# Rework of the start-up loads: bias table and convolution-weight loads and the convolution-weight transpose moved into the first layer's row loop, and the bias-row product moved later in it

A Trainium2 kernel in Tile, reviewed for correctness before it was run.

## The reference

~~~python
import math
import jax, jax.numpy as jnp
from jax import lax
import numpy as np
D_MODEL = 1024
BATCH = 1
SEQ = 256
DEPTH = 2
HEAD_DIM = 64
N_ATT_HEADS = 8
ATT_WIDTH = N_ATT_HEADS * HEAD_DIM
N_CONV_GROUPS = 8
CONV_WIDTH = 512
MIX_WIDTH = ATT_WIDTH + CONV_WIDTH
IN_COLS = 4 * ATT_WIDTH + 4 * CONV_WIDTH
CONV_K = 3
DILATED_CONFIGS = ((128, 1), (512, 4), (2048, 16))
NUM_BUCKETS = 32
MAX_DISTANCE = 1024
Q_BLOCK = 128
EPS = 1e-6
kernel_name = "hymba_dilated_attn_shortconv_encoder"
def rms_norm(x, g):
    xf = x.astype(jnp.float32)
    y = xf * lax.rsqrt(jnp.mean(xf * xf, axis=-1, keepdims=True) + EPS)
    return (y * g.astype(jnp.float32)).astype(x.dtype)
def dilated_offsets(window, dilation):
    half = window // (2 * dilation)
    return jnp.arange(-half, half + 1, dtype=jnp.int32) * dilation
def t5_bucket(rel):
    nb = NUM_BUCKETS // 2
    max_exact = nb // 2
    ret = jnp.where(rel > 0, nb, 0)
    n = jnp.abs(rel)
    nf = jnp.maximum(n, 1).astype(jnp.float32)
    large = max_exact + (jnp.log(nf / max_exact) / math.log(MAX_DISTANCE / max_exact)
                         * (nb - max_exact)).astype(jnp.int32)
    large = jnp.minimum(large, nb - 1)
    return ret + jnp.where(n < max_exact, n, large)
def dilated_attention(q, k, v, rel_bias):
    B, S, H, hd = q.shape
    qf = (q.astype(jnp.float32) * (hd ** -0.5)).transpose(0, 2, 1, 3)
    kf = k.astype(jnp.float32).transpose(0, 2, 1, 3)
    vf = v.astype(jnp.float32).transpose(0, 2, 1, 3)
    offsets = [dilated_offsets(w, d) for (w, d) in DILATED_CONFIGS]
    biases = [rel_bias.astype(jnp.float32)[t5_bucket(o)].T for o in offsets]
    def block(n):
        start = n * Q_BLOCK
        qb = lax.dynamic_slice_in_dim(qf, start, Q_BLOCK, axis=2)
        pos = start + jnp.arange(Q_BLOCK, dtype=jnp.int32)
        lses, outs = [], []
        for off, bias in zip(offsets, biases):
            idx = pos[:, None] + off[None, :]
            valid = (idx >= 0) & (idx < S)
            idx = jnp.clip(idx, 0, S - 1)
            kg = jnp.take(kf, idx, axis=2)
            vg = jnp.take(vf, idx, axis=2)
            s = jnp.einsum('bhqd,bhqmd->bhqm', qb, kg) + bias[None, :, None, :]
            s = jnp.where(valid[None, None], s, -jnp.inf)
            lse = jax.nn.logsumexp(s, axis=-1)
            p = jnp.exp(s - lse[..., None])
            outs.append(jnp.einsum('bhqm,bhqmd->bhqd', p, vg))
            lses.append(lse)
        w = jax.nn.softmax(jnp.stack(lses, axis=0), axis=0)
        return jnp.sum(w[..., None] * jnp.stack(outs, axis=0), axis=0)
    o = lax.map(block, jnp.arange(S // Q_BLOCK, dtype=jnp.int32))
    return o.transpose(1, 0, 3, 2, 4).reshape(B, S, H * hd)
def short_conv(z, w):
    zp = jnp.pad(z, ((0, 0), (1, 1), (0, 0)))
    return zp[:, :-2] * w[0] + zp[:, 1:-1] * w[1] + zp[:, 2:] * w[2]
def setup_inputs(seed: int = 0) -> dict:
    key = jax.random.key(seed)
    ks = jax.random.split(key, 10)
    f32 = jnp.float32
    x = jax.random.normal(ks[0], (BATCH, SEQ, D_MODEL), f32)
    c = jax.random.normal(ks[1], (BATCH, D_MODEL), f32)
    w_ada = jax.random.normal(ks[2], (DEPTH, D_MODEL, 3 * D_MODEL), f32) * (0.5 * D_MODEL ** -0.5)
    b_ada = jax.random.normal(ks[3], (DEPTH, 3 * D_MODEL), f32) * 0.02
    pre_norm_g = 1.0 + 0.05 * jax.random.normal(ks[4], (DEPTH, D_MODEL), f32)
    w_in = jax.random.normal(ks[5], (DEPTH, D_MODEL, IN_COLS), f32) * (D_MODEL ** -0.5)
    conv_w = jax.random.normal(ks[6], (DEPTH, CONV_K, CONV_WIDTH), f32) * (CONV_K ** -0.5)
    rel_bias = jax.random.normal(ks[7], (NUM_BUCKETS, N_ATT_HEADS), f32) * 0.5
    w_out = jax.random.normal(ks[8], (DEPTH, MIX_WIDTH, D_MODEL), f32) * (MIX_WIDTH ** -0.5)
    post_norm_g = 1.0 + 0.05 * jax.random.normal(ks[9], (DEPTH, D_MODEL), f32)
    return {"x": x, "c": c, "w_ada": w_ada, "b_ada": b_ada, "pre_norm_g": pre_norm_g,
            "w_in": w_in, "conv_w": conv_w, "rel_bias": rel_bias, "w_out": w_out,
            "post_norm_g": post_norm_g}
def reference(x, c, w_ada, b_ada, pre_norm_g, w_in, conv_w, rel_bias, w_out, post_norm_g):
    B, S, _ = x.shape
    A, Cw = ATT_WIDTH, CONV_WIDTH
    c_act = jax.nn.silu(c)
    for l in range(DEPTH):
        mod = c_act @ w_ada[l] + b_ada[l]
        shift, scale, gate = jnp.split(mod, 3, axis=-1)
        h = rms_norm(x, pre_norm_g[l]) * (1.0 + scale[:, None, :]) + shift[:, None, :]
        proj = h @ w_in[l]
        q = proj[..., 0:A].reshape(B, S, N_ATT_HEADS, HEAD_DIM)
        k = proj[..., A:2 * A].reshape(B, S, N_ATT_HEADS, HEAD_DIM)
        v = proj[..., 2 * A:3 * A].reshape(B, S, N_ATT_HEADS, HEAD_DIM)
        g_att = proj[..., 3 * A:4 * A]
        o0 = 4 * A
        u = proj[..., o0:o0 + Cw]
        b_gate = proj[..., o0 + Cw:o0 + 2 * Cw]
        c_gate = proj[..., o0 + 2 * Cw:o0 + 3 * Cw]
        g_conv = proj[..., o0 + 3 * Cw:o0 + 4 * Cw]
        att = dilated_attention(q, k, v, rel_bias).astype(h.dtype) * jax.nn.silu(g_att)
        cnv = b_gate * short_conv(c_gate * u, conv_w[l]) * jax.nn.silu(g_conv)
        mix = jnp.concatenate([att, cnv], axis=-1) @ w_out[l]
        x = x + gate[:, None, :] * rms_norm(mix, post_norm_g[l])
    return x
_drawn_inputs = setup_inputs
def setup_inputs(seed=0):
    import zlib
    import numpy as np
    out = dict(_drawn_inputs(seed))
    spreads = {}
    factors = {}
    for name, (base, spread) in spreads.items():
        noise = np.random.default_rng([zlib.crc32(name.encode()), seed]).standard_normal(out[name].shape)
        drawn = base * np.exp(spread * noise) if base else spread * noise
        out[name] = __import__('jax').numpy.asarray(drawn.astype(out[name].dtype))
    for name, factor in factors.items():
        out[name] = (out[name] * factor).astype(out[name].dtype)
    return out
~~~

## The kernel before

This version passed the check below.

~~~python
import math
from contextlib import ExitStack
import numpy as np
import concourse.bass as bass
import concourse.tile as tile
from concourse import mybir
from concourse._compat import with_exitstack
F32 = mybir.dt.float32
F32R = mybir.dt.float32r
AF = mybir.ActivationFunctionType
ALU = mybir.AluOpType
P = 128
S = 256
D = 1024
KC = D // P
DEPTH = 2
HD = 64
NH = 8
AW = NH * HD
CW = 512
IN_COLS = 4 * AW + 4 * CW
EPS = 1e-6
NB = 32
MAXD = 1024
CONFIGS = ((128, 1), (512, 4), (2048, 16))
MASKED = -1e30
NT = S // P
WC = 256
GATE_AT = ((0, 3), (None, 1))
ROWS_AT = (6, 5)
MODS_AT = (1, 2, 4, 5)
HEAD_AT = ((2, 2, 3, 4, 5, 6, 6, 7), (0, 0, 1, 2, 3, 4, 5, 6))
LAST_SPLIT = (2, 0, 1, 3)
LAST_ORDER = "v store q0 k0 q1 k1 g"
OUT_K = (4, 6, 0, 2)
ROW_ORDER = "q0 q1 sums k0 cols k1 g v"
FIRST_ORDER = "qk sums bias cols lead g v"
MANUAL = {mybir.EngineType.PE, mybir.EngineType.Activation, mybir.EngineType.DVE}
LAST = ((0, 512, 1024), (0, 512, 768, 1024))
HEAT = (4, 4, 2, 2)
LEAD = (2, 1, 1, 1, 1, 0, 0, 0)
def bucket_rows():
    rel = np.arange(-(S - 1), S)[::-1]
    nb = NB // 2
    ex = nb // 2
    n = np.abs(rel)
    nf = np.maximum(n, 1).astype(np.float32)
    large = ex + (np.log(nf / np.float32(ex)) / np.float32(math.log(MAXD / ex)) * np.float32(nb - ex)).astype(np.int32)
    large = np.minimum(large, nb - 1)
    b = np.where(rel > 0, nb, 0) + np.where(n < ex, n, large)
    count = np.zeros(rel.shape, np.int64)
    for w, d in CONFIGS:
        count += (n % d == 0) & (n <= (w // (2 * d)) * d)
    rows = np.zeros((NB + 1, 2 * S), np.float32)
    rows[b, np.arange(rel.size)] = 1.0
    rows[NB, : rel.size] = np.where(count > 0, np.log(np.maximum(count, 1)), MASKED)
    return rows
@with_exitstack
def encoder_kernel(ctx, tc, x, c, w_ada, b_ada, pre_g, w_in, conv_w, rel_bias, w_out, post_g, rows, out):
    nc = tc.nc
    const = ctx.enter_context(tc.tile_pool(name="const", bufs=1))
    wp = ctx.enter_context(tc.tile_pool(name="wp", bufs=6))
    act = ctx.enter_context(tc.tile_pool(name="act", bufs=1))
    work = ctx.enter_context(tc.tile_pool(name="work", bufs=2))
    small = ctx.enter_context(tc.tile_pool(name="small", bufs=2))
    pm = ctx.enter_context(tc.tile_pool(name="pm", bufs=5, space=bass.MemoryType.PSUM))
    ps = ctx.enter_context(tc.tile_pool(name="ps", bufs=3, space=bass.MemoryType.PSUM))
    dram = ctx.enter_context(tc.tile_pool(name="dram", bufs=1, space=bass.MemoryType.DRAM))
    warm = const.tile([P, 1], F32, name="warm")
    nc.vector.memset(warm, 0.0)
    nc.scalar.activation(warm, warm, AF.Silu)
    ident = const.tile([P, P], F32, name="ident")
    nc.gpsimd.memset(ident, 1.0)
    nc.gpsimd.affine_select(ident, ident, pattern=[[1, P]], base=0, channel_multiplier=-1,
                            compare_op=ALU.is_equal, fill=0.0)
    neg_half = const.tile([P, 1], F32, name="neg_half")
    nc.gpsimd.memset(neg_half, -0.5)
    x_sb = act.tile([P, NT, D], F32, name="x_sb")
    x_v = x[0].rearrange("(t p) d -> p t d", p=P)
    for t in range(NT):
        nc.sync.dma_start(x_sb[:, t], x_v[:, t])
    vec = [work.tile([n, P], F32, name=f"vec{n}", tag="junk", bufs=3) for n in (8, 88)]
    nc.scalar.dma_start(vec[0], c[0].rearrange("(r p) -> r p", p=P))
    nc.scalar.dma_start(vec[1][0:48], b_ada.rearrange("l (r p) -> (l r) p", p=P))
    nc.gpsimd.dma_start(vec[1][48:64], pre_g.rearrange("l (r p) -> (l r) p", p=P))
    nc.gpsimd.dma_start(vec[1][64:88], conv_w.rearrange("l t (r p) -> (l t r) p", p=P))
    rb = const.tile([NB + 1, NH], F32, name="rb")
    nc.vector.memset(rb[NB:NB + 1], 1.0)
    nc.gpsimd.dma_start(rb[0:NB], rel_bias)
    rw = work.tile([NB + 1, 2 * S], F32, name="rw", tag="junk", bufs=3)
    nc.gpsimd.dma_start(rw, rows)
    pair = const.tile([P, 2], F32, name="pair")
    nc.vector.memset(pair, 0.0)
    for j in range(4):
        nc.vector.memset(pair[32 * j:32 * j + 1, j % 2:j % 2 + 1], 1.0)
    zeros = act.tile([P, WC], F32, name="zeros", tag="z")
    nc.vector.memset(zeros, 0.0)
    ones = const.tile([P, 32], F32, name="ones")
    nc.vector.memset(ones, 1.0)
    vt = const.tile([P, 96], F32, name="vt")
    c_rep = const.tile([P, KC, 32], F32, name="c_rep")
    scale1 = const.tile([P, DEPTH, KC], F32, name="scale1")
    def vectors(v, o):
        n = v.shape[0]
        vt_ps = ps.tile([P, n], F32, name="ps")
        nc.tensor.transpose(vt_ps, v, ident[:n, :n])
        nc.vector.tensor_copy(vt[:, o:o + n], vt_ps)
    u = const.tile([P, NH, 3 * P], F32, name="u")
    def bias_rows():
        t_ps = ps.tile([NH, 2 * S], F32, name="ps")
        nc.tensor.matmul(t_ps, rb, rw, start=True, stop=True)
        return t_ps
    def store_bias(t_ps):
        t_sb = work.tile([NH, 2 * S], F32, name="t_sb", tag="junk", bufs=3)
        nc.scalar.copy(t_sb, t_ps)
        t_dr = dram.tile([NH, 2 * S], F32, name="t_dr")
        nc.gpsimd.dma_start(t_dr, t_sb)
        return t_dr
    def load_bias(t_dr):
        src = t_dr[:]
        nc.sync.dma_start(u, bass.AP(tensor=src.tensor, offset=src.offset, ap=[[1, P], [2 * S, NH], [1, 3 * P]]))
    def split(raw, shape, parts=None):
        hi, lo = parts or [wp.tile(shape, F32R, name=n, bufs=6) for n in ("hi", "lo")]
        nc.scalar.copy(hi, raw)
        nc.vector.tensor_sub(lo, raw, hi.bitcast(F32))
        return hi, lo
    def load_cols(l, c0):
        raw = wp.tile([P, KC, WC], F32, name="raw")
        nc.sync.dma_start(raw, w_in[l].rearrange("(k p) n -> p k n", p=P)[:, :, c0:c0 + WC])
        return [split(raw[:, :, m * P:(m + 1) * P], [P, KC, P]) for m in range(2)]
    def load_behind(l, c0):
        with tc.issue_after(mod_act.ins), tc.issue_after(mod_dve.ins):
            return load_cols(l, c0)
    def load_raw(l, c0):
        raw = wp.tile([P, KC, WC], F32, name="raw")
        nc.sync.dma_start(raw, w_in[l].rearrange("(k p) n -> p k n", p=P)[:, :, c0:c0 + WC])
        return raw
    def split_part(raw, i):
        return split(raw[:, 4 * i:4 * i + 4, :], [P, 4, WC])
    def load_out(l, k0):
        raw = wp.tile([P, 2, D], F32, name="raw")
        nc.sync.dma_start(raw, w_out[l].rearrange("(k p) n -> p k n", p=P)[:, k0:k0 + 2, :])
        return [split(raw[:, i, :], [P, D]) for i in range(2)]
    def load_ada(l, c0, n):
        raw = wp.tile([P, KC, n], F32, name="raw")
        nc.sync.dma_start(raw, w_ada[l].rearrange("(k p) n -> p k n", p=P)[:, :, c0:c0 + n])
        return raw
    def sumsq(src, junk=None):
        if junk is None:
            junk = work.tile(list(src.shape), F32, name="junk", tag="junk", bufs=3)
        ms = small.tile([P, 1], F32, name="ms", bufs=6)
        nc.scalar.activation(junk, src, AF.Square, scale=1.0 / math.sqrt(D), accum_out=ms)
        return ms
    def rstd_of(*halves):
        me = small.tile([P, 1], F32, name="ms_eps", bufs=4)
        nc.gpsimd.tensor_scalar_add(me, halves[0], EPS)
        for part in halves[1:]:
            part_sum = small.tile([P, 1], F32, name="me", bufs=4)
            nc.gpsimd.tensor_add(part_sum, me, part)
            me = part_sum
        r = small.tile([P, 1], F32, name="rstd", bufs=4)
        last_rstd[0] = nc.gpsimd.tensor_tensor(r, me, neg_half, op=ALU.pow)
        return r
    last_rstd = [None]
    def x_rstd(t, tags=None):
        if tags:
            sq = act.tile([P, D], F32, name=f"sq{t}", tag=tags[t])
            sq = [sq[:, 0:512], sq[:, 512:]]
        else:
            sq = [work.tile([P, 512], F32, name="junk", tag="junk", bufs=3) for _ in range(2)]
        m0 = sumsq(x_sb[:, t, 0:512], sq[0])
        m1 = small.tile([P, 1], F32, name="ms", bufs=6)
        nc.vector.tensor_tensor_reduce(sq[1], x_sb[:, t, 512:], x_sb[:, t, 512:], scale=1.0 / D,
                                       scalar=EPS, op0=ALU.mult, op1=ALU.add, accum_out=m1)
        me = small.tile([P, 1], F32, name="me", bufs=4)
        nc.gpsimd.tensor_add(me, m0, m1)
        r = small.tile([P, 1], F32, name="rstd", bufs=4)
        last_rstd[0] = nc.gpsimd.tensor_tensor(r, me, neg_half, op=ALU.pow)
        return r
    def xhat(t, ms):
        r = rstd_of(*ms)
        xh = work.tile([P, D], F32, name="xhat", tag="row", bufs=2)
        nc.vector.tensor_scalar_mul(xh, x_sb[:, t], r)
        return xh
    hT_hi = act.tile([P, KC, S], F32R, name="hT_hi")
    hT_lo = act.tile([P, KC, S], F32R, name="hT_lo")
    mods = {l: (const.tile([P, KC], F32, name=f"A{l}"), const.tile([P, KC], F32, name=f"B{l}")) for l in range(DEPTH)}
    def modulate(l, src, ks, cols, on_dve=False):
        A, B = mods[l]
        h = work.tile([P, ks.stop - ks.start, cols.stop - cols.start], F32, name="h", bufs=2)
        for i, k in enumerate(range(ks.start, ks.stop)):
            to = h[:, i] if not on_dve else hT_hi[:, k, cols]
            on_act = nc.scalar.activation(to, src[:, i], AF.Identity, scale=A[:, k:k + 1], bias=B[:, k:k + 1])
            if on_dve:
                nc.vector.tensor_scalar(h[:, i], src[:, i], A[:, k:k + 1], B[:, k:k + 1], op0=ALU.mult, op1=ALU.add)
        if not on_dve:
            nc.vector.tensor_copy(hT_hi[:, ks, cols], h)
        return on_act, nc.vector.tensor_sub(hT_lo[:, ks, cols], h, hT_hi[:, ks, cols].bitcast(F32))
    def mm3(o, a, b, first, last, **kw):
        ah, al = a
        bh, bl = b
        nc.tensor.matmul(o, ah, bh, start=first, stop=False, **kw)
        nc.tensor.matmul(o, ah, bl, start=False, stop=False, **kw)
        return nc.tensor.matmul(o, al, bh, start=False, stop=last, **kw)
    def proj_T(l, c0, w=None, pool=pm):
        o = pool.tile([P, 2, S], F32, name="pm" if pool is pm else "ps")
        for m, (wh, wl) in enumerate(w or load_cols(l, c0)):
            for k in range(KC):
                mm3(o[:, m, :], (wh[:, k, :], wl[:, k, :]), (hT_hi[:, k], hT_lo[:, k]), k == 0, k == KC - 1)
        return o
    def ada_load(l, k0, n):
        if n > 1:
            return [load_ada(l, base + k0 * P, n * P) for base in (0, D)]
        raw = wp.tile([P, 2, KC, n * P], F32, name="raw")
        for t in range(2):
            nc.sync.dma_start(raw[:, t], w_ada[l].rearrange("(k p) n -> p k n", p=P)[:, :, t * D + k0 * P:t * D + (k0 + n) * P])
        return [raw[:, t] for t in range(2)]
    def set_mods(l, k0, cols):
        n = cols.shape[-1]
        A, B = [m[:, k0:k0 + n] for m in mods[l]]
        if n == 1:
            shift, gain = vt[:, 8 + 24 * l + k0:9 + 24 * l + k0], vt[:, 56 + 8 * l + k0:57 + 8 * l + k0]
            nc.vector.tensor_scalar(A, cols[:, 1], scale1[:, l, k0:k0 + 1], gain, op0=ALU.add, op1=ALU.mult)
            nc.vector.tensor_scalar_add(B, cols[:, 0], shift)
            return
        nc.vector.tensor_add(A, cols[:, 1], scale1[:, l, k0:k0 + n])
        nc.vector.tensor_mul(A, A, vt[:, 56 + 8 * l + k0:56 + 8 * l + k0 + n])
        nc.vector.tensor_add(B, cols[:, 0], vt[:, 8 + 24 * l + k0:8 + 24 * l + k0 + n])
    def vector_sums(raws, pool, tag):
        for kk in range(KC // 2):
            for kh in range(2):
                k = kk + kh * (KC // 2)
                for raw in raws:
                    if kk == 0:
                        nc.vector.tensor_scalar_mul(raw[:, k], raw[:, k], c_rep[:, k, 0:1])
                    else:
                        nc.vector.scalar_tensor_tensor(raw[:, k], raw[:, k], c_rep[:, k, 0:1], raw[:, k - 1],
                                                       op0=ALU.mult, op1=ALU.add)
        g_ps = pool.tile([P, raws[0].shape[-1]], F32, name=tag)
        for kh in range(2):
            for t in range(2):
                j = 2 * kh + t
                nc.tensor.matmul(g_ps[32 * j:32 * j + 32, :], ones, raws[t][:, (kh + 1) * (KC // 2) - 1, :], start=True, stop=True)
        return take_sums(g_ps)
    def add_sums(g_ps, raws, steps):
        for kk in steps:
            for kh in range(2):
                for t in range(2):
                    j = 2 * kh + t
                    nc.tensor.matmul(g_ps[32 * j:32 * j + 32, :], c_rep[:, kk + kh * (KC // 2), :],
                                     raws[t][:, kk + kh * (KC // 2), :], start=kk == 0, stop=kk == KC // 2 - 1)
    def take_sums(g_ps, copy=nc.scalar.copy):
        acc = work.tile(list(g_ps.shape), F32, name="acc", bufs=5)
        copy(acc, g_ps)
        return acc
    def sums(raws, pool, tag, copy=nc.scalar.copy):
        g_ps = pool.tile([P, raws[0].shape[-1]], F32, name=tag)
        add_sums(g_ps, raws, range(KC // 2))
        return take_sums(g_ps, copy)
    def columns(acc, pool, tag):
        n = acc.shape[-1] // P
        col_ps = pool.tile([P, 2, n], F32, name=tag)
        for b in range(n):
            nc.tensor.matmul(col_ps[:, :, b], acc[:, b * P:(b + 1) * P], pair, start=True, stop=True)
        return col_ps
    gg = {}
    def gate_rows(l, accs):
        row_ps = pm.tile([2, 2, WC], F32, name="pm")
        for q in range(2):
            nc.tensor.matmul(row_ps[:, q], pair, accs[q], start=True, stop=True)
        b_row, g_row = [work.tile([2, 2, WC], F32, name=n, tag="junk", bufs=3) for n in ("b_row", "g_row")]
        nc.gpsimd.dma_start(b_row, b_ada[l, 2 * D:3 * D].rearrange("(h q n) -> h q n", h=2, q=2))
        nc.gpsimd.dma_start(g_row, post_g[l].rearrange("(h q n) -> h q n", h=2, q=2))
        nc.vector.tensor_add(b_row, row_ps, b_row)
        nc.vector.tensor_mul(b_row, b_row, g_row)
        r_dr = dram.tile([2, 2, WC], F32, name=f"r_dr{l}")
        nc.gpsimd.dma_start(r_dr, b_row)
        gg[l] = const.tile([P, 2, 512], F32, name="gg")
        src = r_dr[:]
        nc.gpsimd.dma_start(gg[l], bass.AP(tensor=src.tensor, offset=src.offset, ap=[[0, P], [1, D]]))
    def load_gate(l, q):
        return [load_ada(l, 2 * D + (q + 2 * h) * WC, WC) for h in range(2)]
    gate_acc = {}
    own = [slice(0, HD), slice(HD, P)]
    qkv = {}
    def attention_tiles():
        qkv["v"] = act.tile([P, NT, AW], F32, name="v_sb")
        qkv["q"] = [act.tile([P, 4, S], F32R, name=n) for n in ("q_even", "q_odd")]
        qkv["k"] = act.tile([P, 2, 4, S], F32R, name="k_hh", tag="mix_a")
        qkv["k_lo"] = work.tile([P, 4, S], F32R, name="k_lo", tag="row", bufs=2)
        qkv["o"] = act.tile([P, 4, S], F32, name="att")
    def store_values(v_ps):
        nc.scalar.copy(qkv["v"][:, 0], v_ps[0])
        nc.vector.tensor_copy(qkv["v"][:, 1], v_ps[1])
    def split_heads(i, q_ps, k_ps):
        cs = slice(2 * i, 2 * i + 2)
        for o in range(2):
            hi = qkv["q"][o][own[o], cs]
            nc.scalar.mul(hi, q_ps[own[o]], HD ** -0.5)
            nc.vector.scalar_tensor_tensor(qkv["q"][o][own[1 - o], cs], q_ps[own[o]], HD ** -0.5, hi.bitcast(F32),
                                           op0=ALU.mult, op1=ALU.subtract)
        for o in range(2):
            hi = qkv["k"][own[o], o, cs]
            nc.scalar.copy(hi, k_ps[own[o]])
            nc.scalar.copy(qkv["k"][own[1 - o], o, cs], k_ps[own[o]])
            nc.vector.tensor_sub(qkv["k_lo"][own[o], cs], k_ps[own[o]], hi.bitcast(F32))
    for l in range(DEPTH):
        if l == 0:
            xT = act.tile([P, KC, S], F32, name="xT", tag="mix_a")
            def keep_warm(n):
                h_ps = ps.tile([P, WC], F32, name="ps")
                for _ in range(n):
                    nc.tensor.matmul(h_ps, zeros[:, 0:P], zeros, start=True, stop=True)
            def x_group(t, g, copy):
                tp = pm.tile([P, 4, P], F32, name="pm")
                for i in range(4):
                    k = 4 * g + i
                    nc.tensor.transpose(tp[:, i, :], xhs[t][:, k * P:(k + 1) * P], ident)
                copy(xT[:, 4 * g:4 * g + 4, t * P:(t + 1) * P], tp)
            def load_row(k):
                raw = wp.tile([P, 3 * AW + WC], F32, name="raw")
                cuts = (0, 2 * AW, 3 * AW + WC) if k == 0 else (0, 3 * AW + WC)
                for a, b in zip(cuts, cuts[1:]):
                    row_dma[0] = nc.sync.dma_start(raw[:, a:b], w_in[0, k * P:(k + 1) * P, a:b])
                return raw
            row_dma = [None]
            pieces = [(a, a + 512) for a in range(0, 3 * AW, 512)] + [(3 * AW, 3 * AW + WC)]
            shared = {}
            def row_parts(k):
                if k % 2 == 0:
                    shared["v"] = [wp.tile([P, 2, AW], F32R, name=n, bufs=6) for n in ("hi", "lo")]
                if k % 4 == 0:
                    shared["g"] = [wp.tile([P, 4, WC], F32R, name=n, bufs=6) for n in ("hi", "lo")]
                qk = [wp.tile([P, 2 * AW], F32R, name=n, bufs=6) for n in ("hi", "lo")]
                v = [w[:, k % 2] for w in shared["v"]]
                g = [w[:, k % 4] for w in shared["g"]]
                return qk, v, g, [[w[:, 0:AW] for w in qk], [w[:, AW:] for w in qk], v, g]
            with tc.manual_schedule(engines=MANUAL):
                ada_raw = ada_load(0, 0, 1)
                raw = load_row(0)
                keep_warm(HEAT[0])
                rs = [x_rstd(0, ("att", "u_sb"))]
                vectors(vec[0], 0)
                keep_warm(HEAT[1])
                nc.scalar.activation(c_rep, vt[:, 0:KC, None].to_broadcast([P, KC, 32]), AF.Silu)
                rs.append(x_rstd(1, ("att", "u_sb")))
                xhs = [work.tile([P, D], F32, name="xhat", tag="row", bufs=2) for t in range(NT)]
                for t in range(NT):
                    nc.vector.tensor_scalar_mul(xhs[t], x_sb[:, t], rs[t])
                    for g in range(2 - t):
                        x_group(t, g, nc.scalar.copy)
                acc = sums(ada_raw, ps, "ps", nc.vector.tensor_copy)
                vectors(vec[1], 8)
                for i in range(DEPTH):
                    nc.vector.tensor_scalar_add(scale1[:, i], vt[:, 16 + 24 * i:24 + 24 * i], 1.0)
                keep_warm(HEAT[2])
                q_ps = [pm.tile([P, 2, S], F32, name="pm") for _ in range(2)]
                k_ps = [pm.tile([P, 2, S], F32, name="pm") for _ in range(2)]
                v_ps = [pool.tile([P, AW], F32, name=n) for pool, n in ((pm, "pm"), (ps, "ps"))]
                g0_ps = ps.tile([P, 2, S], F32, name="ps")
                next_row = row_parts(0)
                for k in range(KC):
                    (wh, wl), (vh, vl), (gh, gl), to = next_row
                    if k == 0:
                        set_mods(0, 0, columns(acc, ps, "ps"))
                        for (a, b), w in list(zip(pieces, to))[:LEAD[0]]:
                            nc.scalar.copy(w[0], raw[:, a:b])
                        keep_warm(HEAT[3])
                    if k + 1 < KC:
                        ada_raw = ada_load(0, k + 1, 1)
                    mod_act, mod_dve = modulate(0, xT[:, k:k + 1, :], slice(k, k + 1), slice(0, S), on_dve=k == 0)
                    if k == 0:
                        x_group(1, 1, nc.scalar.copy)
                        for (a, b), w in list(zip(pieces, to))[:LEAD[0]]:
                            nc.vector.tensor_sub(w[1], raw[:, a:b], w[0].bitcast(F32))
                    if k == 1:
                        t_dr = store_bias(t_ps)
                    rest = list(zip(pieces, to))[LEAD[k]:]
                    if k == KC - 1:
                        rest = [rest[i] for i in LAST_SPLIT]
                    for (a, b), w in rest:
                        split(raw[:, a:b], None, w)
                    if k + 1 < KC:
                        raw = load_row(k + 1)
                    first, last = k == 0, k == KC - 1
                    parts = {"q0": (q_ps[0], wh, wl, 0), "q1": (q_ps[1], wh, wl, WC), "k0": (k_ps[0], wh, wl, 2 * WC),
                             "k1": (k_ps[1], wh, wl, 3 * WC), "g": (g0_ps, gh, gl, 0)}
                    if last:
                        w_u = load_cols(0, 4 * AW)
                        with tc.issue_after(row_dma[0].ins):
                            load_bias(t_dr)
                        attention_tiles()
                    def lead_split(k):
                        for (a, b), w in list(zip(pieces, next_row[3]))[:LEAD[k]]:
                            split(raw[:, a:b], None, w)
                    for item in (FIRST_ORDER if first else LAST_ORDER if last else ROW_ORDER).split():
                        if item == "qk":
                            for i, (a, b) in enumerate(((wh, hT_hi), (wh, hT_lo), (wl, hT_hi))):
                                for o, c0 in ((q_ps, 0), (k_ps, AW)):
                                    for m in range(4):
                                        cs = slice(c0 + m * P, c0 + (m + 1) * P)
                                        nc.tensor.matmul(o[m // 2][:, m % 2, :], a[:, cs], b[:, k],
                                                         start=i == 0 and m % 2 == 0, stop=False, skip_group_check=True)
                        elif item == "v":
                            for t in range(NT):
                                ts_ = slice(t * P, (t + 1) * P)
                                mm3(v_ps[t], (hT_hi[:, k, ts_], hT_lo[:, k, ts_]), (vh, vl), first, last)
                        elif item in parts:
                            o, ch, cl, c0 = parts[item]
                            for m in range(2):
                                cs = slice(c0 + m * P, c0 + (m + 1) * P)
                                mm3(o[:, m, :], (ch[:, cs], cl[:, cs]), (hT_hi[:, k], hT_lo[:, k]),
                                    first and m == 0, last, skip_group_check=True)
                        elif item == "bias":
                            t_ps = bias_rows()
                        elif item == "store":
                            store_values(v_ps)
                        elif item == "sums":
                            next_row = row_parts(k + 1)
                            acc = sums(ada_raw, ps, "ps", nc.vector.tensor_copy if first else nc.scalar.copy)
                            if not first:
                                lead_split(k + 1)
                        elif item == "lead":
                            lead_split(k + 1)
                        else:
                            set_mods(0, k + 1, columns(acc, ps, "ps"))
                sg0 = act.tile([P, 2, S], F32, name="sg0")
            nc.scalar.copy(sg0, g0_ps)
            nc.scalar.activation(warm, hT_lo[:, KC - 1, 0:1].bitcast(F32), AF.Exp, scale=0.0)
        else:
            w = load_behind(l, 0)
            q_ps = [proj_T(l, i * WC, w if i == 0 else None) for i in range(2)]
            k_ps = [proj_T(l, AW + i * WC) for i in range(2)]
        if l > 0:
            attention_tiles()
            with tc.issue_after(mod_act.ins), tc.issue_after(mod_dve.ins):
                store_values(v_ps)
        for i in range(2):
            split_heads(i, q_ps[i], k_ps[i])
        pT, turned, taken = {}, {}, {}
        def attend(h):
            o, m = h % 2, h // 2
            s_ps = ps.tile([P, NT, S], F32, name="ps")
            for t in range(NT):
                q = qkv["q"][o][:, m, t * P:(t + 1) * P]
                nc.tensor.matmul(s_ps[:, t, :], q, qkv["k"][:, o, m, :], start=True, stop=False)
                nc.tensor.matmul(s_ps[:, t, :], q[own[o]], qkv["k_lo"][own[o], m, :], start=False, stop=True)
            pr_sb = work.tile([P, NT, S], F32, name="prob", bufs=3)
            mx = small.tile([P, NT], F32, name="mx", bufs=4)
            sm = small.tile([P, NT], F32, name="sm", bufs=4)
            for t in range(NT):
                nc.vector.tensor_tensor_reduce(pr_sb[:, t, :], s_ps[:, t, :], u[:, h, t * P:t * P + S][:, ::-1], scale=-1.0,
                                               scalar=3.0e38, op0=ALU.add, op1=ALU.min, accum_out=mx[:, t:t + 1])
            for t in range(NT):
                nc.scalar.activation(pr_sb[:, t, :], pr_sb[:, t, :], AF.Exp, scale=-1.0, bias=mx[:, t:t + 1],
                                     accum_out=sm[:, t:t + 1])
            rc = small.tile([P, NT], F32, name="rc", bufs=4)
            nc.vector.reciprocal(rc, sm)
            for t in range(NT):
                nc.vector.tensor_scalar_mul(pr_sb[:, t, :], pr_sb[:, t, :], rc[:, t:t + 1])
            t_ps = ps.tile([P, NT, S], F32, name="ps")
            for t in range(NT):
                for kt in range(NT):
                    turned[h] = nc.tensor.transpose(t_ps[:, kt, t * P:(t + 1) * P], pr_sb[:, t, kt * P:(kt + 1) * P], ident)
            pT[h] = work.tile([P, NT, S], F32, name="pT", bufs=3)
            (nc.vector.tensor_copy, nc.scalar.copy)[h % 2](pT[h], t_ps)
            if h % 2 == 0:
                return
            a_ps = ps.tile([P, S], F32, name="ps")
            for kt in range(NT):
                for hh in (h - 1, h):
                    taken[h] = nc.tensor.matmul(a_ps[(hh % 2) * HD:(hh % 2 + 1) * HD, :], qkv["v"][:, kt, hh * HD:(hh + 1) * HD],
                                     pT[hh][:, kt, :], start=kt == 0, stop=kt == NT - 1)
            nc.scalar.copy(qkv["o"][:, h // 2], a_ps)
        nxt = l + 1 < DEPTH
        if nxt:
            parts = const.tile([32, P], F32, name="parts")
        def mods_task(s):
            yield
            yield
            acc = (vector_sums if s == 2 else sums)(ada_load(l + 1, 2 * s, 2), pm, "pm")
            nc.gpsimd.dma_start(parts[8 * s:8 * s + 8], acc[0:P:32].rearrange("j (b p) -> j b p", p=P))
            if s < 3:
                return
            yield
            yield
            col_ps = pm.tile([P, 4, 2, 2, 2], F32, name="pm")
            nc.tensor.transpose(col_ps.rearrange("p s h t b -> p (s h t b)"), parts, ident[:32, :32])
            cols = small.tile([P, 2, KC], F32, name="cols", bufs=1)
            half = small.tile([P, 4, 2, 2], F32, name="half", bufs=1)
            nc.vector.tensor_copy(half, col_ps[:, :, 0])
            nc.vector.tensor_add(cols.rearrange("p t (s b) -> p s t b", b=2), col_ps[:, :, 1], half)
            set_mods(l + 1, 0, cols)
        def gate_task(q):
            yield
            yield
            gate_acc.setdefault(l, []).append((vector_sums if q == l else sums)(load_gate(l, q), pm, "pm"))
        def rows_task():
            with tc.issue_after(last_rstd[0].ins):
                gate_rows(l, gate_acc[l])
            yield
        o0 = 4 * AW
        u_sb = act.tile([P, 4, S], F32, name="u_sb")
        z = act.tile([P, 4, S + 2], F32, name="z")
        y = act.tile([P, 4, S], F32, name="y", tag="u_sb")
        nc.vector.memset(z[:, :, 0:1], 0.0)
        nc.vector.memset(z[:, :, S + 1:S + 2], 0.0)
        halves = [slice(0, 2), slice(2, 4)]
        starts = [[] for _ in range(16)]
        heads = [[h for h in range(NH) if HEAD_AT[l][h] == i] for i in range(16)]
        for q, at in enumerate(GATE_AT[l]):
            if at is not None:
                starts[at].append(gate_task(q))
        starts[ROWS_AT[l]].append(rows_task())
        if nxt:
            for q, at in enumerate(MODS_AT):
                starts[at].append(mods_task(q))
        running = []
        step = [0]
        def side():
            for h in heads[step[0]]:
                with tc.high_priority(1000):
                    attend(h)
            running.extend(starts[step[0]])
            step[0] += 1
            for t in list(running):
                try:
                    next(t)
                except StopIteration:
                    running.remove(t)
        def chunk(c0, use, w=None, pool=pm):
            use(proj_T(l, c0, w, pool))
            side()
        for i, hs in enumerate(halves):
            chunk(o0 + i * WC, lambda o: nc.scalar.copy(u_sb[:, hs], o), w_u if l + i == 0 else None, ps if l == 0 and i == 1 else pm)
        for i, hs in enumerate(halves):
            chunk(o0 + 2 * CW + i * WC, lambda o: nc.vector.tensor_mul(z[:, hs, 1:S + 1], o, u_sb[:, hs]))
        for m in range(4):
            wv = [vt[:, 72 + 12 * l + 4 * tap + m:73 + 12 * l + 4 * tap + m] for tap in range(3)]
            nc.scalar.activation(y[:, m], z[:, m, 0:S], AF.Copy, scale=wv[0])
            nc.vector.scalar_tensor_tensor(y[:, m], z[:, m, 1:S + 1], wv[1], y[:, m], op0=ALU.mult, op1=ALU.add)
            nc.vector.scalar_tensor_tensor(y[:, m], z[:, m, 2:S + 2], wv[2], y[:, m], op0=ALU.mult, op1=ALU.add)
        sg = z[:, :, 1:S + 1]
        cnv = act.tile([P, 2, 4, S], F32R, name="mix_a")
        def conv_gates():
            for i, hs in enumerate(halves):
                chunk(o0 + 3 * CW + i * WC, lambda o: nc.scalar.activation(sg[:, hs], o, AF.Silu))
                nc.vector.tensor_mul(y[:, hs], y[:, hs], sg[:, hs])
        def conv_b():
            for i, hs in enumerate(halves):
                chunk(o0 + CW + i * WC, lambda o: nc.vector.tensor_mul(y[:, hs], o, y[:, hs]))
        def conv_split(hs):
            nc.scalar.copy(cnv[:, 0, hs], y[:, hs])
            nc.vector.tensor_sub(cnv[:, 1, hs], y[:, hs], cnv[:, 0, hs].bitcast(F32))
        if l > 0:
            conv_gates()
            conv_b()
        else:
            conv_b()
            conv_gates()
        for hs in halves:
            conv_split(hs)
        sga = act.tile([P, 4, S], F32, name="sga", tag="q_odd")
        for i, hs in enumerate(halves):
            silu = lambda o: nc.scalar.activation(sga[:, hs], o, AF.Silu)
            if l + i == 0:
                silu(sg0)
            else:
                chunk(3 * AW + i * WC, silu)
        for hs in halves:
            nc.vector.tensor_mul(qkv["o"][:, hs], qkv["o"][:, hs], sga[:, hs])
            nc.scalar.copy(hT_hi[:, hs], qkv["o"][:, hs])
            nc.vector.tensor_sub(hT_lo[:, hs], qkv["o"][:, hs], hT_hi[:, hs].bitcast(F32))
        def mix_k(k, ts_):
            if k < 4:
                return hT_hi[:, k, ts_], hT_lo[:, k, ts_]
            return cnv[:, 0, k - 4, ts_], cnv[:, 1, k - 4, ts_]
        cuts = [[slice(0, 512), slice(512, 1024)] for _ in range(NT)]
        if not nxt:
            cuts[1][1:] = [slice(512, 768), slice(768, 1024)]
        o_ps = [[pm.tile([P, cs.stop - cs.start], F32, name="pm") for cs in cuts[t]] for t in range(NT)]
        def out_k(t, w, k, n, first, last):
            cs = cuts[t][n]
            mm3(o_ps[t][n], mix_k(k, slice(t * P, (t + 1) * P)), (w[0][:, cs], w[1][:, cs]), first, last)
        def out_pair(w, k0, ts):
            for kk in range(2):
                for t in ts:
                    for n in range(len(cuts[t])):
                        out_k(t, w[kk], k0 + kk, n, k0 + kk == OUT_K[0], False)
        out_pair(load_out(l, OUT_K[0]), OUT_K[0], range(NT))
        side()
        w1 = load_out(l, OUT_K[1])
        with tc.issue_after(turned[NH - 1].ins):
            out_pair(w1, OUT_K[1], range(1) if nxt else range(NT))
        side()
        w2 = load_out(l, OUT_K[2])
        with tc.issue_after(taken[NH - 1].ins):
            out_pair(w2, OUT_K[2], range(1))
        side()
        while running or any(starts[step[0]:]) or any(heads[step[0]:]):
            side()
        w = load_out(l, OUT_K[3])
        if nxt:
            vw_raw = [load_raw(l + 1, 2 * AW + i * WC) for i in range(2)]
            gw = load_gate(l + 1, 0)
        og = [[work.tile([P, 512], F32, name="og", tag=("prob", "pT")[t], bufs=3) for _ in range(2)] for t in range(NT)]
        mso = [[], []]
        def last_products(t, n):
            for kk in range(2):
                out_k(t, w[kk], OUT_K[3] + kk, n, False, kk == 1)
        def squares(t, n):
            mso[t].append(sumsq(o_ps[t][n]))
        def gated(t, n):
            cs = cuts[t][n]
            half, at = cs.start // 512, slice(cs.start % 512, (cs.stop - 1) % 512 + 1)
            nc.vector.tensor_mul(og[t][half][:, at], o_ps[t][n], gg[l][:, half, at])
        def residual(t, cols=(0, 512, 1024)):
            r = rstd_of(*mso[t])
            for i, (a, b) in enumerate(zip(cols, cols[1:])):
                nc.vector.scalar_tensor_tensor(x_sb[:, t, a:b], og[t][a // 512][:, a % 512:a % 512 + b - a], r,
                                               x_sb[:, t, a:b], op0=ALU.mult, op1=ALU.add)
                if not nxt:
                    (nc.sync, nc.scalar)[i % 2].dma_start(out[0, t * P:(t + 1) * P, a:b], x_sb[:, t, a:b])
        if not nxt:
            for t in range(NT):
                if t > 0:
                    out_pair(w2, OUT_K[2], (t,))
                for n in range(len(cuts[t])):
                    last_products(t, n)
                    squares(t, n)
                    gated(t, n)
                residual(t, LAST[t])
            continue
        def chunks(xh, t, g):
            tp = ps.tile([P, 4, P], F32, name="ps")
            for i in range(4):
                k = 4 * g + i
                nc.tensor.transpose(tp[:, i, :], xh[:, k * P:(k + 1) * P], ident)
            return tp
        def inputs(tp, t, g):
            for i in (0, 2):
                last = modulate(l + 1, tp[:, i:i + 2], slice(4 * g + i, 4 * g + i + 2), slice(t * P, (t + 1) * P))
            return last
        with tc.manual_schedule(engines=MANUAL):
            for n in range(2):
                last_products(0, n)
                squares(0, n)
                gated(0, n)
            residual(0)
            r0 = x_rstd(0)
            out_pair(w1, OUT_K[1], (1,))
            vw = [[split_part(vw_raw[0], 0)]]
            xh0 = work.tile([P, D], F32, name="xhat", tag="row", bufs=2)
            nc.vector.tensor_scalar_mul(xh0, x_sb[:, 0], r0)
            vw[0].append(split_part(vw_raw[0], 1))
            vw.append([[act.tile([P, 4, WC], F32R, name=f"vw_{n}", tag=n) for n in ("q_even", "q_odd")]])
            split(vw_raw[1][:, 0:4], None, vw[1][0])
            out_pair(w2, OUT_K[2], (1,))
            last_products(1, 0)
            squares(1, 0)
            gated(1, 0)
            tps = [chunks(xh0, 0, g) for g in range(2)]
            inputs(tps[0], 0, 0)
            last_products(1, 1)
            squares(1, 1)
            gated(1, 1)
            inputs(tps[1], 0, 1)
            vw[1].append([wp.tile([P, 4, WC], F32R, name=n, bufs=6) for n in ("hi", "lo")])
            nc.scalar.copy(vw[1][1][0], vw_raw[1][:, 4:8])
            residual(1)
            r1 = x_rstd(1)
            xh1 = work.tile([P, D], F32, name="xhat", tag="row", bufs=2)
            nc.vector.tensor_scalar_mul(xh1, x_sb[:, 1], r1)
            nc.vector.tensor_sub(vw[1][1][1], vw_raw[1][:, 4:8], vw[1][1][0].bitcast(F32))
            v_ps = [pm.tile([P, AW], F32, name="pm") for _ in range(NT)]
            def values(t, i, part):
                ts_ = slice(t * P, (t + 1) * P)
                wh, wl = vw[i][part]
                for kk in range(4):
                    k = 4 * part + kk
                    mm3(v_ps[t][:, i * WC:(i + 1) * WC], (hT_hi[:, k, ts_], hT_lo[:, k, ts_]),
                        (wh[:, kk, :], wl[:, kk, :]), k == 0, k == KC - 1)
            g_ps = pm.tile([P, WC], F32, name="pm")
            add_sums(g_ps, gw, range(2))
            for i in range(2):
                values(0, 0, i)
            values(0, 1, 0)
            add_sums(g_ps, gw, range(2, 4))
            gate_acc[l + 1] = [take_sums(g_ps)]
            tps = [chunks(xh1, 1, g) for g in range(2)]
            inputs(tps[0], 1, 0)
            mod_act, mod_dve = inputs(tps[1], 1, 1)
            values(0, 1, 1)
            for i in range(2):
                values(1, i, 0)
                values(1, i, 1)
_INS = ["x", "c", "w_ada", "b_ada", "pre_norm_g", "w_in", "conv_w", "rel_bias", "w_out", "post_norm_g"]
def kernel(**inputs):
    import concourse.bacc as bacc
    from concourse.bass_utils import run_bass_kernel_spmd as run
    nc = bacc.Bacc("TRN2", target_bir_lowering=False, num_devices=1)
    arrays = {f"in_{n}": np.ascontiguousarray(inputs[n]) for n in _INS}
    arrays["offset_rows"] = bucket_rows()
    args = [nc.dram_tensor(n, a.shape, mybir.dt.from_np(a.dtype), kind="ExternalInput").ap() for n, a in arrays.items()]
    args.append(nc.dram_tensor("out_0", (1, S, D), F32, kind="ExternalOutput").ap())
    with tile.TileContext(nc, schedule_with_timeline_sim=True) as tc:
        encoder_kernel(tc, *args)
    r = run(nc, [arrays], core_ids=[0])
    return r.results[0]["out_0"]
~~~

## The change

The opening of the kernel is relieved of data that the first products do not need. The relative-bias table, the bucket rows and the convolution weights are now loaded on the sync queue during the second trip of the row loop. They are turned into bias rows and per-channel columns on the fourth trip. The pre-norm gains join the AdaLN bias on the scalar queue, so the first transpose covers 64 vectors and the 24 convolution vectors get their own.

~~~diff
--- before.py
+++ after.py
@@ -33,9 +33,11 @@
 LAST_SPLIT = (2, 0, 1, 3)
 LAST_ORDER = "v store q0 k0 q1 k1 g"
 OUT_K = (4, 6, 0, 2)
 ROW_ORDER = "q0 q1 sums k0 cols k1 g v"
-FIRST_ORDER = "qk sums bias cols lead g v"
+FIRST_ORDER = "qk sums cols lead g v"
+BIAS_AT = 3
+LATE_AT = 1
 MANUAL = {mybir.EngineType.PE, mybir.EngineType.Activation, mybir.EngineType.DVE}
 LAST = ((0, 512, 1024), (0, 512, 768, 1024))
 HEAT = (4, 4, 2, 2)
 LEAD = (2, 1, 1, 1, 1, 0, 0, 0)
@@ -78,18 +80,20 @@
     x_sb = act.tile([P, NT, D], F32, name="x_sb")
     x_v = x[0].rearrange("(t p) d -> p t d", p=P)
     for t in range(NT):
         nc.sync.dma_start(x_sb[:, t], x_v[:, t])
-    vec = [work.tile([n, P], F32, name=f"vec{n}", tag="junk", bufs=3) for n in (8, 88)]
+    vec = [work.tile([n, P], F32, name=f"vec{n}", tag="junk", bufs=3) for n in (8, 64)]
     nc.scalar.dma_start(vec[0], c[0].rearrange("(r p) -> r p", p=P))
     nc.scalar.dma_start(vec[1][0:48], b_ada.rearrange("l (r p) -> (l r) p", p=P))
-    nc.gpsimd.dma_start(vec[1][48:64], pre_g.rearrange("l (r p) -> (l r) p", p=P))
-    nc.gpsimd.dma_start(vec[1][64:88], conv_w.rearrange("l t (r p) -> (l t r) p", p=P))
+    nc.scalar.dma_start(vec[1][48:64], pre_g.rearrange("l (r p) -> (l r) p", p=P))
     rb = const.tile([NB + 1, NH], F32, name="rb")
     nc.vector.memset(rb[NB:NB + 1], 1.0)
-    nc.gpsimd.dma_start(rb[0:NB], rel_bias)
     rw = work.tile([NB + 1, 2 * S], F32, name="rw", tag="junk", bufs=3)
-    nc.gpsimd.dma_start(rw, rows)
+    late = work.tile([24, P], F32, name="vec24", tag="junk", bufs=3)
+    def late_loads():
+        nc.sync.dma_start(rb[0:NB], rel_bias)
+        nc.sync.dma_start(rw, rows)
+        nc.sync.dma_start(late, conv_w.rearrange("l t (r p) -> (l t r) p", p=P))
     pair = const.tile([P, 2], F32, name="pair")
     nc.vector.memset(pair, 0.0)
     for j in range(4):
         nc.vector.memset(pair[32 * j:32 * j + 1, j % 2:j % 2 + 1], 1.0)
@@ -372,17 +376,17 @@
                     if k == 0:
                         x_group(1, 1, nc.scalar.copy)
                         for (a, b), w in list(zip(pieces, to))[:LEAD[0]]:
                             nc.vector.tensor_sub(w[1], raw[:, a:b], w[0].bitcast(F32))
-                    if k == 1:
-                        t_dr = store_bias(t_ps)
                     rest = list(zip(pieces, to))[LEAD[k]:]
                     if k == KC - 1:
                         rest = [rest[i] for i in LAST_SPLIT]
                     for (a, b), w in rest:
                         split(raw[:, a:b], None, w)
                     if k + 1 < KC:
                         raw = load_row(k + 1)
+                    if k == LATE_AT:
+                        late_loads()
                     first, last = k == 0, k == KC - 1
                     parts = {"q0": (q_ps[0], wh, wl, 0), "q1": (q_ps[1], wh, wl, WC), "k0": (k_ps[0], wh, wl, 2 * WC),
                              "k1": (k_ps[1], wh, wl, 3 * WC), "g": (g0_ps, gh, gl, 0)}
                     if last:
@@ -392,8 +396,11 @@
                         attention_tiles()
                     def lead_split(k):
                         for (a, b), w in list(zip(pieces, next_row[3]))[:LEAD[k]]:
                             split(raw[:, a:b], None, w)
+                    if k == BIAS_AT:
+                        t_dr = store_bias(bias_rows())
+                        vectors(late, 72)
                     for item in (FIRST_ORDER if first else LAST_ORDER if last else ROW_ORDER).split():
                         if item == "qk":
                             for i, (a, b) in enumerate(((wh, hT_hi), (wh, hT_lo), (wl, hT_hi))):
                                 for o, c0 in ((q_ps, 0), (k_ps, AW)):
@@ -410,10 +417,8 @@
                             for m in range(2):
                                 cs = slice(c0 + m * P, c0 + (m + 1) * P)
                                 mm3(o[:, m, :], (ch[:, cs], cl[:, cs]), (hT_hi[:, k], hT_lo[:, k]),
                                     first and m == 0, last, skip_group_check=True)
-                        elif item == "bias":
-                            t_ps = bias_rows()
                         elif item == "store":
                             store_values(v_ps)
                         elif item == "sums":
                             next_row = row_parts(k + 1)
~~~

## The check

The check is the build for the chip, then a run in the instruction-level simulator with its race detector on. The run must end, and the outputs must be finite and agree with the reference within bounds. The ways it can end:

A. it passes
B. a data race: two accesses to the same memory (SBUF, PSUM or DRAM) that nothing orders, a PSUM bank conflict among them
C. a semaphore race: a wait that different increments can meet, or an increment or clear that is not ordered with a wait and can change what the wait sees
D. deadlock or hang: instructions wait on each other for ever, whether the build finds the cycle, the simulator stops, or the run times out
E. NaN or inf turns up in an output or on the way
F. wrong values: finite, but they differ from the reference by more than the check allows
G. a read of memory that was never written or still holds another tile's data, or an access out of bounds
H. the build refuses the kernel: no space, an operand or instruction that the hardware rules do not allow, or a check of the builder such as low-precision accumulation
I. the chip stops the program with an error

## The review, before the run

**`junk` slots (tag with `bufs=3`).** This is the riskiest area, because four small tiles plus `t_sb` now share three slots.
- The order of first writes is `vec8`, `vec64`, `rw`, `late`, `t_sb`.
- `rw` takes the third, free slot.
- `late` needs one released slot. `vec8` is read only by `vectors(vec[0], 0)`, long before trip 1.
- `t_sb` at trip 3 needs another. `vec64` is read only by `vectors(vec[1], 8)`, before the loop.
- No other `junk` tile is written in between, because `x_rstd` is called with `("att", "u_sb")` there.
- Every release lies earlier in the PE order than its taker, so there is no cycle.

**PSUM tag `ps` (three banks).**
- From the end of trip 0, `g0_ps` and `v_ps[1]` hold two banks into trip 7. One bank rotates.
- At `BIAS_AT = 3` the bias product needs that bank. Its last user is `col_ps` of trip 2, released by the DVE reads in `set_mods(0, 3, ...)`, which come earlier in DVE order.
- The bank then passes from `t_ps` to the ACT copy into `t_sb`, to the `late` transpose, to the DVE copy into `vt`, and to `sums` of trip 3.
- PE issues bias, transpose, q0, q1, sums. ACT issues modulate, splits, `t_sb`, `acc`. DVE issues modulate, split subtractions, the `vt` copy. No engine waits for something behind itself in another engine's manual order.
- The old code held `t_ps` from trip 0 into trip 1. Trip 0 now has less pressure on the banks.

**PSUM accumulation.** `q_ps`, `k_ps`, `v_ps` and `g0_ps` are open groups at trip 3. The bias product with `start=True` and the transpose go to a separate bank. The Trainium skill's PSUM page limits the clearing of the written-bits to the addressed bank and quadrants, so the open groups keep theirs.

**`raw` slots and the sync queue.**
- By `LATE_AT = 1` the issued loads are ada0, row0, ada1, row1, ada2, row2: exactly six slots, with no wait before `late_loads()`.
- The late DMAs use no `raw` slot.
- Sync is not in `MANUAL`. Even in code order the late loads come before ada3 and row3, hence before what trip 3 needs.

**`vt` columns.**
- `vectors(vec[1], 8)` writes 8..71: 48 rows of `b_ada`, then 16 of `pre_g`.
- `vectors(late, 72)` writes 72..95. `late` holds 2·3·4 = 24 rows.
- `scale1` and `set_mods` read below 72. The convolution reads `72 + 12 * l + 4 * tap + m`, at most 95, after the loop.
- Nothing reads 72..95 before it is written, and all 64 rows of `vec[1]` are loaded (0:48 and 48:64).

**`rb` and `rw`.**
- Row 32 of `rb` is set by the DVE memset and rows 0..31 by the DMA, so the 33-row contraction reads no unwritten bytes.
- Tile orders the PE read behind both DMAs.

**DRAM `t_dr`.**
- It is stored at trip 3 by gpsimd and loaded at trip 7 in `load_bias(t_dr)`. The variable is bound before use.
- The largest element read is 127 + 7·512 + 383 = 4094, below 4096.
- The hand-built access pattern and the store/load pair are those of the passing version, only with less time between them. The ordering must come from the tracked DRAM dependency, which the passing version also needed.

**Legality.**
- The moved DMAs neither cast, transpose nor accumulate, so the scalar and sync queues may carry them.
- Transposes of 64 and 24 rows use `ident[:n, :n]`, as the earlier 8 and 88 did.
- SBUF use does not grow, since `late` lives in an existing slot.
- The removed `"bias"` item is gone from both `FIRST_ORDER` and the dispatch, so it cannot fall into the `else` branch.

**Numerics.** The values and operations are the same; only their time changes.

**Least trust:** the block under `if k == BIAS_AT:`. It sends two more tiles through the single rotating `ps` bank under manual order. The trace above finds no wait that turns back on itself.

A 94%, B 1%, C 0.5%, D 2%, E 0.5%, F 0.5%, G 0.5%, H 0.7%, I 0.3%

Forecast: A.

## The result

The version passed the check. It also gave the right result on a Trainium2 chip.

## An earlier try

An earlier version of this change deadlocked:

~~~text
DeadlockException: Deadlock detected!
Tile z_2503 (needed by I-2505, InstMemset from kernel.py::513) is waiting for a slot of tag 'z' (without tag= or offset=, a tile's tag is its name) of pool 'act' (bufs=1); all of that tag's slots are held by z_893.
Tile ps_492 (needed by I-493, InstMatmult from kernel.py::110) is waiting for a slot of tag 'ps' (without tag= or offset=, a tile's tag is its name) of pool 'ps' (bufs=3); all of that tag's slots are held by ps_213, ps_214, ps_490.
Tile raw_722 (needed by I-723, InstDMACopy from kernel.py::220) is waiting for a slot of tag 'raw' (without tag= or offset=, a tile's tag is its name) of pool 'wp' (bufs=6); all of that tag's slots are held by raw_475, raw_488, raw_562, raw_579, raw_642, raw_657.
If the tiles on a line above must be live at the same time, raise bufs= for their tag or give some of them another tag.
  line 713, in kernel: with tile.TileContext(nc, schedule_with_timeline_sim=True) as tc:
~~~

From that version to this one:

~~~diff
--- before.py
+++ after.py
@@ -377,8 +377,6 @@
                         x_group(1, 1, nc.scalar.copy)
                         for (a, b), w in list(zip(pieces, to))[:LEAD[0]]:
                             nc.vector.tensor_sub(w[1], raw[:, a:b], w[0].bitcast(F32))
-                    if k == BIAS_AT + 1:
-                        t_dr = store_bias(t_ps)
                     rest = list(zip(pieces, to))[LEAD[k]:]
                     if k == KC - 1:
                         rest = [rest[i] for i in LAST_SPLIT]
@@ -400,7 +398,7 @@
                         for (a, b), w in list(zip(pieces, next_row[3]))[:LEAD[k]]:
                             split(raw[:, a:b], None, w)
                     if k == BIAS_AT:
-                        t_ps = bias_rows()
+                        t_dr = store_bias(bias_rows())
                         vectors(late, 72)
                     for item in (FIRST_ORDER if first else LAST_ORDER if last else ROW_ORDER).split():
                         if item == "qk":
~~~

## Why

**The single rotating `ps` bank decides this change, and the earlier try shows it.** Pool `ps` has three slots. `v_ps[1]` and `g0_ps` take two at their first writes in trip 0 and keep them until they are copied out, once the last row's products into them are done. From trip 1 on, every other `ps` tile in the loop shares the third.

**The earlier try.** It issued `t_ps = bias_rows()` and then `vectors(late, 72)` under `if k == BIAS_AT:`. The copy `store_bias(t_ps)` stood under `if k == BIAS_AT + 1:`, after that trip's `modulate`. The diff between the tries does not touch `BIAS_AT = 3`.

The report says `ps_492`, needed by I-493, waits while `ps_213`, `ps_214` and `ps_490` hold the slots. The two tiles with neighbouring numbers fit `v_ps[1]` and `g0_ps`, which the code creates one after the other. `ps_490` fits `t_ps`, and `ps_492` fits the `vt_ps` created next in `vectors`.

In code order the holder `t_ps` is written first, the waiting transpose comes next, and the copy that frees `t_ps` comes a trip later. All three engines are in `MANUAL`, so code order binds each.
- PE stood at the transpose, waiting for a slot.
- The slot waited for the ACT copy of trip 4.
- On ACT that copy lies behind the `acc` copy of trip 3 and the `modulate` of trip 4. The first needs the sums of trip 3 and the second its columns, which PE issues after the transpose.

That is a closed cycle. The other two lines follow from it. The `raw` slots belong to loads whose readers never came. `z_2503` waits for the earlier `z_893`.

**Why this version holds.** `t_dr = store_bias(bias_rows())` puts the ACT copy ahead of the transpose in code order. ACT reaches it after `modulate` and the splits of trip 3.
- `modulate` needs the columns of trip 2, which are earlier on PE.
- The splits of trip 3 first-write no `hi` or `lo` tile, because the `qk` pair of row 3 was started by `lead_split` in trip 2, and `row_parts` gives row 3 the `v` pair of row 2 and the `g` pair of row 0, both already written. Each tile of the `qk` pair was the seventh of its tag and could take a slot freed by the products of trip 0.
- So nothing ahead of the copy waits for PE work behind the transpose. The DVE copy into `vt` then frees the bank for `sums`.

**Why the old form could hold `t_ps` across a trip.** In trip 0 the order was "qk sums bias cols lead g v". When `cols` came, with `t_ps` still held, `g0_ps` and `v_ps[1]` had no slot yet, so `cols` still found one. Trip 1 copied `t_ps` out before its own sums.

**The `junk` slots.** `vec8`, `vec64` and `rw` fill the three slots, `late` needs one release and `t_sb` needs a second. `vec64` supplies it through `vectors(vec[1], 8)`, before the loop. One more `junk` tile ahead of `t_sb` would leave it the slot of `rw`, which the bias product has already read; two more that stay held could put the ACT copy behind the transpose that reads `late` (not run).

**Values.** `vectors(vec[1], 8)` fills columns 8 to 71 and `vectors(late, 72)` fills 72 to 95. A wrong offset could overwrite gains or leave convolution taps unwritten (not run). The check and the chip run both gave right values.

**Not settled.** No run shows whether other values of `BIAS_AT` or `LATE_AT` build, or how much time the change saves.

## On a chip

A simulator pass rests on a model of the written-bits for the open accumulations in `q_ps` and `k_ps`, where the second column block of each bank starts with `start=False` and relies on the first block's clear; the skill's PSUM page gives the measured rule that supports this. Here the chip run also gave the right result, which agrees with that rule for this kernel, while speed is not shown.

## The review in hindsight

The forecast was right. The deciding step was the PSUM count: "One bank rotates", followed by the order "PE issues bias, transpose, q0, q1, sums. ACT issues modulate, splits, `t_sb`, `acc`." The place of `t_sb` ahead of `acc` in the ACT order is what separates this version from the try that deadlocked, and the review named the `if k == BIAS_AT:` block as the place of least trust.

Two steps were loose. "Every release lies earlier in the PE order than its taker" is not well put, because `rw` and `late` are written by sync DMAs and `t_sb` by ACT; what matters is that the readers of `vec8` and `vec64` come before the loop. The review also put the splits ahead of the `t_sb` copy without counting the `hi` and `lo` slots they write. Counting first writes against `bufs=6` shows that the splits of trip 3 open no new tile, so the conclusion stands.

## What to carry to other kernels

When a product is moved later in a loop under manual order, recount the PSUM slots at the new place: tiles that had no slot at the old place may hold one for the rest of the loop at the new one. If one slot rotates, put the reader that frees a tile in code order before the next first write of that tag, and check that nothing ahead of that reader on its engine needs work behind the waiting write. In a deadlock report, place each waiter and holder in code order first; lines about later tiles may only be consequences.
